# A change to a kernel

A Trainium2 kernel in raw Bass for eight cores. Each change is traced through the code before it is run; then its result is given, and at the end why.

## The inputs

From the reference program:

~~~python
D_MODEL = 2048
BATCH = 4
SEQ = 2048
DEPTH = 1
DEC_BATCH = 128
DEC_SEQ = 1
RWKV_HEADS = 16
HEAD_SIZE = 64
RWKV_WIDTH = RWKV_HEADS * HEAD_SIZE
LORA_RANK = 64
LRU_WIDTH = 1024
LRU_BLOCKS = 16
LRU_BLOCK = LRU_WIDTH // LRU_BLOCKS
CONV_W = 4
LRU_C = 8.0
SHIFT_W = 3 * RWKV_WIDTH + 2 * LORA_RANK
IN_W = SHIFT_W + RWKV_WIDTH + 2 * LRU_WIDTH + 2 * D_MODEL
RMS_EPS = 1e-6
GN_EPS = 1e-5 * HEAD_SIZE
def setup_inputs(seed: int = 0) -> dict:
    key = jax.random.key(seed)
    ks = jax.random.split(key, 32)
    f32 = jnp.float32
    L = DEPTH
    def nrm(k, shape, scale):
        return jax.random.normal(k, shape, f32) * scale
    a_c = jax.random.uniform(ks[26], (L, LRU_WIDTH), f32, minval=0.9, maxval=0.999)
    a_base = a_c ** (1.0 / LRU_C)
    lru_lambda = jnp.log(a_base) - jnp.log1p(-a_base)
    return {
        "x_prompt": nrm(ks[0], (BATCH, SEQ, D_MODEL), 1.0),
        "x_sample": nrm(ks[1], (DEC_BATCH, DEC_SEQ, D_MODEL), 1.0),
        "state_shift": nrm(ks[2], (L, DEC_BATCH, SHIFT_W), 1.0),
        "state_wkv": nrm(ks[3], (L, DEC_BATCH, RWKV_HEADS, HEAD_SIZE, HEAD_SIZE), 0.3),
        "state_conv": nrm(ks[4], (L, DEC_BATCH, CONV_W - 1, LRU_WIDTH), 1.0),
        "state_lru": nrm(ks[5], (L, DEC_BATCH, LRU_WIDTH), 0.5),
        "norm_g": 1.0 + nrm(ks[6], (L, D_MODEL), 0.02),
        "w_in": nrm(ks[7], (L, D_MODEL, IN_W), D_MODEL ** -0.5),
        "rwkv_mu": jax.random.uniform(ks[8], (L, SHIFT_W), f32),
        "w_decay0": jax.random.uniform(ks[9], (L, RWKV_WIDTH), f32, minval=-5.0, maxval=-0.5),
        "w_decay_up": nrm(ks[10], (L, LORA_RANK, RWKV_WIDTH), 0.5 * LORA_RANK ** -0.5),
        "w_iclr0": nrm(ks[11], (L, RWKV_WIDTH), 0.3),
        "w_iclr_up": nrm(ks[12], (L, LORA_RANK, RWKV_WIDTH), LORA_RANK ** -0.5),
        "k_k": 0.85 + nrm(ks[13], (L, RWKV_WIDTH), 0.05),
        "k_a": 1.0 + nrm(ks[14], (L, RWKV_WIDTH), 0.05),
        "r_k": nrm(ks[15], (L, RWKV_HEADS, HEAD_SIZE), 0.1),
        "ln_x_g": 1.0 + nrm(ks[16], (L, RWKV_WIDTH), 0.02),
        "ln_x_b": nrm(ks[17], (L, RWKV_WIDTH), 0.02),
        "w_out_rwkv": nrm(ks[18], (L, RWKV_WIDTH, D_MODEL), RWKV_WIDTH ** -0.5),
        "conv_w": nrm(ks[19], (L, CONV_W, LRU_WIDTH), CONV_W ** -0.5),
        "conv_b": nrm(ks[20], (L, LRU_WIDTH), 0.02),
        "lru_gx_w": nrm(ks[21], (L, LRU_BLOCKS, LRU_BLOCK, LRU_BLOCK), LRU_BLOCK ** -0.5),
        "lru_gx_b": nrm(ks[22], (L, LRU_WIDTH), 0.02),
        "lru_ga_w": nrm(ks[23], (L, LRU_BLOCKS, LRU_BLOCK, LRU_BLOCK), LRU_BLOCK ** -0.5),
        "lru_ga_b": nrm(ks[24], (L, LRU_WIDTH), 0.02),
        "lru_lambda": lru_lambda,
        "w_out_lru": nrm(ks[25], (L, LRU_WIDTH, D_MODEL), LRU_WIDTH ** -0.5),
        "w_out": nrm(ks[27], (L, D_MODEL, D_MODEL), D_MODEL ** -0.5),
        "final_norm_g": 1.0 + nrm(ks[28], (D_MODEL,), 0.02),
    }
~~~

## The kernel

This version passes the check below. Parts that the changes do not touch are left out, as marked.

~~~python
import numpy as np
import concourse.bass as bass
import concourse.mybir as mybir
from concourse.bass_utils import run_bass_kernel_spmd
F32 = mybir.dt.float32
BF16 = mybir.dt.bfloat16
AF = mybir.ActivationFunctionType
ALU = mybir.AluOpType
AX = mybir.AxisListType
NCORES = 8
D = 2048
CW = 1024
INW = 10368
SHW = 3200
PT = 512
NS = 16
NCOL = PT + NS
NCH = 8
G0, MU0, WD0, WI0, KK0, KA0, RK0, LG0, LB0, CW0, CB0, GXB0, GAB0, LAM0, NPV = (
    0, 16, 41, 49, 57, 65, 73, 81, 89, 97, 129, 137, 145, 153, 161)
DSC = 0.6065306597126334
ROWS = [slice(0, 64), slice(64, 128)]
FULL = [False, False, True, True]
SAMP = [False, False, False, True]
RINGS = {"z": [0, 1], "m": [3, 4], "p": [2, 5, 6], "c": [7], "mz": [0, 1, 2], "my": [4, 5, 6], "ms": [3, 7]}
NW = 6
NWO = 11
TILES = [8, 0, 1, 2, 3, 4, 5, 6, 7]
def unit(n):
    return n // 16 * 2 + n % 2, n % 16 // 2
class Plan:
    def __init__(self):
        self.steps = []
        self.order = {"P": [], "A": [], "D": []}
        self.bank = {}
        self.fills = [0] * 8
        self.turn = dict.fromkeys(RINGS, 0)
        self.blocks = []
        self.block = {}
        self.last = []
        self.num = {}
        self.count = {}
    def fix(self, key, b):
        self.bank.setdefault(key, []).append((b, self.fills[b]))
        self.fills[b] += 1
    def take(self, key, name, n=1):
        for _ in range(n):
            self.fix(key, RINGS[name][self.turn[name] % len(RINGS[name])])
            self.turn[name] += 1
    def use(self, name, where, key):
        if name not in self.block:
            self.block[name] = len(self.blocks)
            self.blocks.append((name, where))
            self.last.append(key)
        self.last[self.block[name]] = key
    def weights(self, st):
        k, p = st[:2]
        if k in COLUMN and st[-1] == 0:
            self.use((k, p // 2) + st[2:-1], COLUMN[k] + (st[3] * 8 if k == "z" else 0) + st[2], st[:-1])
        elif k == "z24":
            self.use((k, p // 2), 24, st)
    def add(self, *st):
        k = st[0]
        self.num[st] = self.count[k] = self.count.get(k, -1) + 1
        if k in ("mz", "my"):
            self.take(st, k, 2)
            self.take(st, "ms")
            if k == "mz":
                self.use(st, 49 + st[2] * 16 + st[1], st)
        elif k == "ot":
            self.take(st, "ms")
        elif k == "fo":
            for cg in range(4):
                self.fix(st, self.num[st] % 2 * 4 + cg)
        self.steps.append(st)
        for x in self.order.values():
            x.append(st)
COLUMN = {"z": 0, "rg": 25, "lz": 33, "lg": 41}
WEIGHT = {"z": 2, "rg": 2, "lz": 2, "lg": 2, "h": 1.5, "g": 1.5, "y": 2, "kks": 2, "bos": 2, "pm": 3, "pv": 3, "lora": 1,
          "sb": 3}
LANES = {"xs": (1.0, 13.0), "z0": (-2.0, -1.64), "lora0": (-1.61, -1.561), "kk0": (-1.501, -1.154), "cl0": (-1.354, -1.305), "kkr0": (-1.305, -1.256), "av0": (-1.256, -1.158), "ex0": (-1.158, -1.06), "a0": (-1.0, -0.7), "t0": (-0.7, -0.288), "t40": (-0.288, -0.205), "t50": (-0.205, -0.164), "ta0": (-0.164, -0.081), "pp0": (-0.081, -0.04), "h0": (-0.2, 0.94), "lz0": (-0.23, 0.0), "lc0": (0.34, 0.39), "la0": (0.53, 0.585), "lh0": (0.585, 0.64), "z1": (-2.0, -1.67), "lora1": (-1.55, -1.512), "kk1": (-1.512, -1.399), "cl1": (-1.399, -1.362), "kkr1": (-1.362, -1.324), "av1": (-1.324, -1.248), "bo1": (-1.248, -1.105), "ex1": (-1.135, -1.06), "a1": (-1.03, -0.663), "t1": (-0.663, -0.297), "t41": (-0.297, -0.223), "t51": (-0.223, -0.187), "ta1": (-0.187, -0.113), "pp1": (-0.113, -0.077), "rt1": (-0.077, -0.04), "h1": (-0.2, 0.745), "y1": (0.745, 0.94), "sb1": (1.21, 1.535), "pm1": (1.535, 1.596), "rg1": (1.596, 1.758), "pv1": (1.758, 1.819), "pn1": (1.839, 1.88), "lg1": (0.6, 0.87), "lz1": (-0.23, 0.0), "lc1": (0.34, 0.45), "la1": (0.53, 0.585), "lh1": (0.585, 0.64), "lb0": (0.17, 0.17), "lb1": (0.17, 0.17)}
def lane(steps, name, n):
    first, last = LANES[name + str(unit(n)[0] // 2)]
    w = [0 if st[0] in ("sh", "rs", "lc", "lo") else WEIGHT.get(st[0], 1) for st in steps]
    out, done, mid = [], 0, first
    for st, v in zip(steps, w):
        mid = first + (last - first) * (done + v / 2) / max(sum(w), 1) if v else mid
        out.append((n + mid, st))
        done += v
    return out
def quarters(*key):
    return [key + (q,) for q in range(4)]
def unit_steps(n):
    p, hp = unit(n)
    full = FULL[p]
    gs = range(2) if full else range(1)
    z = []
    for g in range(3) if full else (1, 2):
        z += quarters("z", p, hp, g) + [("sh", p, hp, g)]
    a = [("am", p, hp, 1, g) for g in gs] + [("y1", p, hp)] + [("am", p, hp, 0, g) for g in gs] + [("qa", p, hp)]
    a += [("lx", p, hp, 0, 0), ("ly", p, hp, 0), ("tk", p, hp, 0), ("tk", p, hp, 1)]
    t = []
    for lev in range(1, 4):
        t += [("lx", p, hp, lev, 0), ("lx", p, hp, lev, 1), ("ly", p, hp, lev)]
        if lev == 1:
            t.append(("wv", p, hp))
    parts = {
        "z": z, "lora": [("lora", p, hp)], "kk": [("kk", p, hp), ("kks", p, hp)], "cl": [("cl", p, hp)],
        "kkr": [("kkr", p, hp)], "av": [("av", p, hp), ("km", p, hp)], "ex": [("ex", p, hp), ("b2", p, hp)], "a": a, "t": t,
        "t4": [("ly", p, hp, 4), ("lx", p, hp, 4, 0)], "t5": [("lx", p, hp, 5, 0)],
        "ta": [("ta", p, hp, 0), ("ta", p, hp, 1)], "pp": [("pp", p, hp)],
        "h": [("h0", p, hp), ("g", p, hp)] + [("h", p, hp, ch) for ch in range(NCH)],
        "lz": quarters("lz", p, hp) + [("lc", p, hp)], "lb": [("lb", p, hp)], "lc": [("lgate", p, hp)], "la": [("la", p, hp)], "lh": [("lh", p, hp)]}
    if full:
        parts.update({
            "bo": [("bo", p, hp), ("bos", p, hp)], "rt": [("rt", p, hp)], "y": [("y", p, hp), ("ye", p, hp)],
            "pm": [("pm", p, hp)], "rg": quarters("rg", p, hp) + [("rs", p, hp)], "pv": [("pv", p, hp)],
            "pn": [("pn", p, hp), ("po", p, hp)], "lg": quarters("lg", p, hp) + [("lo", p, hp)]})
    if SAMP[p]:
        parts["sb"] = [("sb", p, hp, i) for i in range(5)] + [("sy", p, hp)]
    out = []
    for name, steps in parts.items():
        out += lane(steps, name, n)
    return out
def xstage(p):
    return [("x", p, t) for t in range(4)] + [("xt", p, k) for k in range(16)]
class Work:
    def __init__(self, us, after, banks):
        self.us, self.after, self.banks = us, after, banks
        self.place = self.start = self.end = None
def worklist():
    w = {}
    def op(st, engine, us, *after, banks=()):
        w[st, engine] = Work(us, list(after), list(banks))
# ... lines 135 to 149 left out
        st = ("z24", p)
        last = [(st, "D")]
# ... lines 152 to 163 left out
        def of(k, *rest, back=0):
            return (k,) + (unit(n - back) if n >= back else ("-", n)) + rest
        def projection(k, g, done):
            for q in range(4):
                st = of(k, *g, q)
                banks = []
                if q == 0:
                    banks.append(("z", 1, 1, done[:1]))
                if q == 3 and (samp or k == "z" and g == (0,) and p == 2):
                    banks.append(("m", 1, 1, done[-1:]))
                op(st, "P", 0.9 + 0.6 * len(banks) * (q == 3), (of(k, *g, q - 1), "P"), (("z24", p), "P"), banks=banks)
        def pe(st, us, engine, us2, *after, ring="p", n=1, more=(), times=1):
            op(st, "P", us, *after, banks=[(ring, n, times, [(st, engine)])])
            op(st, engine, us2, (st, "P"), *more)
        done = [of("b2", back=1), "D"]
        done = tuple(done)
# ... lines 180 to 185 left out
        st = of("lora")
# ... lines 187 to 238 left out
        st = of("lc")
# ... lines 240 to 243 left out
        done = [(of("lgate"), "A")]
# ... lines 245 to 268 left out
            for i in range(5):
                st = of("sb", i)
                op(st, "G", 2, (of("b2"), "A") if i == 0 else (of("sb", i - 1), "P"), (("sb", 3, hp - 1, 4), "P"), (("xts", 3), "D"))
                op(st, "P", 0.6, (st, "G"), banks=[("p", 2, 1, [(st, "D")])])
                op(st, "D", 1.4 if i == 1 else 2.7, (st, "P"), (of("sb", i - 1), "D"), (("sy", 3, hp - 1), "S"))
            op(of("sy"), "S", 8, (of("sb", 4), "D"))
    return w
AHEAD, HOP = 0.3, 0.15
def planned():
    plan = Plan()
    z0 = LANES["z0"][0]
    rows = [(-9 + i / 32, st) for i, st in enumerate(xstage(0) + [("z24", 0), ("zl", 0)])]
    rows += [(z0 + i / 32, st) for i, st in enumerate(xstage(1) + [("z24", 1), ("zl", 1)] + [("st", i) for i in range(5)])]
    xs = xstage(2) + xstage(3) + [("x", 3, 4), ("xts", 3)]
    rows += [(LANES["xs"][0] + (LANES["xs"][1] - LANES["xs"][0]) * i / len(xs), st) for i, st in enumerate(xs)]
    rows += [(13.6, ("z24", 2)), (13.6, ("zl", 2)), (13.9, ("z24", 3)), (13.9, ("zl", 3))]
    for n in range(32):
        rows += unit_steps(n)
    work = worklist()
    waiting = {e: {} for e in "PADGS"}
    begun = {}
    for place, st in sorted(rows, key=lambda row: row[0]):
        plan.num[st] = plan.count[st[0]] = plan.count.get(st[0], -1) + 1
        begun[st] = None
        for e in "PADGS":
# ... lines 294 to 299 left out
        x.banks = [(ring, n, times, [work[e] for e in empty]) for ring, n, times, empty in x.banks]
    free = dict.fromkeys("PADGS", 0.0)
    held = {}
    def empty(ring, now):
        return [b for b in RINGS[ring] if all(e.end is not None and e.end + HOP <= now for e in held.get(b, ()))]
    now = 0.0
    while any(waiting.values()):
        front = min(q[0].place for kinds in waiting.values() for q in kinds.values())
        idle = True
        for e, kinds in waiting.items():
# ... lines 310 to 331 left out
            for ring, n, times, by in best.banks:
                own = empty(ring, now)[:n]
                for b in own:
                    held[b] = by
                taken[ring] = own, times
            if taken:
                key = st[:-1] if st[0] in COLUMN else ("g",) + st[1:3] if st[0] == "h" else st
                if len(taken) == 2 and st[0] == "lgate":
                    for b, c in zip(taken["p"][0], taken["m"][0]):
                        plan.fix(key, b)
                        plan.fix(key, c)
                else:
                    for own, times in taken.values():
# ... lines 345 to 353 left out
        if idle:
            now = min([x for x in list(free.values()) if x > now] + [a.end + HOP for a in work.values()
                                                                    if a.end is not None and a.end + HOP > now + 1e-9])
    plan.steps = sorted(begun, key=lambda st: (begun[st] is None, begun[st]))
    plan.add("fence")
    for j in range(16):
        for st in (("mz", j, 0), ("mz", j, 1), ("my", j, 0), ("my", j, 1)):
            plan.add(*st)
        if j:
            plan.add("ot", j - 1)
    for t in TILES:
        plan.add("fo", t)
    return plan
def build():
    nc = bass.Bass("TRN2", target_bir_lowering=False)
    plan = planned()
    pe, act, dve, pool, sp = nc.tensor, nc.scalar, nc.vector, nc.gpsimd, nc.sync
    def din(name, shape):
        return nc.dram_tensor(name, shape, F32, kind="ExternalInput").ap()
    def dout(name, shape):
        return nc.dram_tensor(name, shape, F32, kind="ExternalOutput").ap()
# ... lines 375 to 402 left out
    def sb(name, shape, dt):
        return nc.sbuf_tensor("s_" + name, shape, dt).__enter__()
    pb = [nc.psum_tensor("pb%d" % i, [128, 512], F32).__enter__() for i in range(8)]
# ... lines 406 to 423 left out
    GXW = sb("GXW", [128, 8, 64], BF16)
    GAW = sb("GAW", [128, 8, 64], BF16)
# ... lines 426 to 442 left out
    SA = sb("SA", [128, NS], F32)
    hlast = sb("hlast", [128, 16, 1], BF16)
    LW = sb("LW", [128, 2 * PT + NS], BF16)
    hTB = sb("hTB", [128, 16, 2 * PT + NS], BF16)
    HA = sb("HA", [128, 16, 2 * PT + NS], BF16)
    hTA = HA
    ORT, OGT = HA[:, 0:8, :], HA[:, 8:16, :]
    HT = [hTA, hTB]
    WB = [sb("WB%d" % i, [128, 16, 128], BF16) for i in range(NW)]
    AN = 25344
    ARENA = sb("ARENA", [128, AN], F32)
    at = [0]
    def carve(nbytes, dt=F32):
        o = at[0]
        at[0] += nbytes // 4
        assert at[0] <= AN, at[0]
        x = ARENA[:, o:o + nbytes // 4]
        return x if dt == F32 else x.bitcast(BF16)
    def blocks(nbytes, *shape):
        x = carve(nbytes, BF16)
        if len(shape) == 2:
            return x.rearrange("p (c l) -> p c l", l=shape[1])
        return x.rearrange("p (w c l) -> p w c l", c=shape[1], l=shape[2])
    xn = carve(4 * D * 2, BF16).rearrange("p (t d) -> p t d", t=4)
    XT0 = carve(D * 4)
    end = at[0]
    at[0] = 0
# ... lines 470 to 472 left out
    DG = carve(NS * 64 * 2, BF16)
    BONb = [carve(NCOL * 2, BF16) for _ in range(4)]
    RTP = [blocks(1024, NCH, 64) for _ in range(2)]
    assert at[0] <= end
    at[0] = end
    Rt, Kt, Vt, CL, AI, KM, T2, T1 = [carve(NCOL * 4) for _ in range(8)]
    RKV = [Rt, Kt, Vt]
    EPt = carve(NCH * 65 * 4).rearrange("p (c l) -> p c l", l=65)
    lru0 = at[0]
    XP, XC, GX, GA, E2t, SG = [carve(NCOL * 4) for _ in range(6)]
    XT1 = ARENA[:, lru0:lru0 + D]
    XS = carve(NS * 4)
    XCB = carve(NCOL * 2, BF16)
    ARP = [blocks(2048, NCH, 128) for _ in range(2)]
    KTP, BTP, VBP = [[blocks(1024, NCH, 64) for _ in range(2)] for _ in range(3)]
    states = at[0]
    TOKP = [blocks(3072, 3, NCH, 64) for _ in range(2)]
    AW = blocks(2048, 2, NCH, 64)
    MSKP = [blocks(2048, 2, NCH, 64) for _ in range(2)]
    MSBP = [blocks(2048, 2, NCH, 64) for _ in range(2)]
    XQ = [blocks(2048, 2, NCH, 64) for _ in range(2)]
    YL = [blocks(1024, NCH, 64) for _ in range(2)]
    TAUP = [blocks(2048, 2, NCH, 64) for _ in range(2)]
    PTP = [blocks(1024, NCH, 64) for _ in range(2)]
    HBP = [blocks((NCH + 1) * 128, NCH + 1, 64) for _ in range(2)]
    HD = [carve(64 * 4) for _ in range(2)]
    STIN = [ARENA[0:NS, states + o:states + o + w] for o, w in ((0, SHW), (SHW, 3072), (SHW + 3072, 1024))]
    at[0] = 0
    MT = carve(16 * (2 * PT + NS) * 2, BF16).rearrange("p (j c) -> p j c", j=16)
    WOB = [[blocks(2048, 8, 128) for _ in range(2)] for _ in range(2)]
    GT = [[carve(PT * 4) for _ in range(2)] + [carve(NS * 4)] for _ in range(2)]
    STG = [carve(PT * 4) for _ in range(2)]
    JUNK = [WOB[q // 2][q % 2].rearrange("p a b -> p (a b)").bitcast(F32) for q in range(4)]
    WOUT = [carve(D * 2, BF16) for _ in range(NWO)]
    hflat = hTB[:].rearrange("p a b -> p (a b)").bitcast(F32)
    OUTB = [hflat[:, i * D:(i + 1) * D] for i in range(3)]
    FG = hflat[:, 3 * D:4 * D]
    def pv(off, i):
        return pvec[:, off + i:off + i + 1]
    def c3(t):
        return t[:, 0:PT].rearrange("p (c l) -> p c l", l=64)
    sems = {}
    def s(name):
        if name not in sems:
            sems[name] = nc.alloc_semaphore(name=name)
        return sems[name]
    def room(key, i=0):
        b, u = plan.bank[key][i]
        return s("done%d" % b), u
    def fill(key, i=0):
        return s("full%d" % plan.bank[key][i][0])
    def filled(key, i=0):
        b, u = plan.bank[key][i]
        return s("full%d" % b), u + 1
    def empty(key, i=0):
        return s("done%d" % plan.bank[key][i][0])
    def emptied(key, i=0):
        b, u = plan.bank[key][i]
        return s("done%d" % b), u + 1
    def num(*st):
        return plan.num[st]
    def ps(key, i=0):
        return pb[plan.bank[key][i][0]]
    def nu(p, hp):
        return p // 2 * 16 + hp * 2 + p % 2
    def fu(p, hp):
        return nu(p, hp) - 16
    def before(p, hp, k):
        return unit(nu(p, hp) - k)
    def ocols(p):
        return slice(p % 2 * PT, p % 2 * PT + width(p))
    def parts(p):
        return [slice(0, PT), slice(PT, NCOL)] if SAMP[p] else [slice(0, PT)]
    def width(p):
        return NCOL if SAMP[p] else PT
    def plan_am(p, hp, x):
        return [("am", p, hp, x, g) for g in (range(2) if FULL[p] else range(1))]
    def wslot(k):
        return WB[k % NW]
    def cols(p):
        return slice(p % 2 * PT, p % 2 * PT + PT)
# ... lines 554 to 558 left out
        def load(k):
            if k >= NW:
                pool.wait_ge(*filled(plan.last[k - NW], -1))
            if k < len(plan.blocks):
                where = w_in[plan.blocks[k][1]]
            else:
                where = wout_d[NWO + k - len(plan.blocks)]
            pool.dma_start(out=wslot(k)[:].rearrange("p a b -> p (a b)"), in_=where).then_inc(s("wb%d" % (k % NW)), 16)
        def load_branches(j):
            for i in range(2):
                if j >= 2:
                    pool.wait_ge(*filled(("my", j - 2, i), -1))
                pool.dma_start(out=WOB[j % 2][i].rearrange("p a b -> p (a b)"), in_=(worw_d, wolru_d)[i][j]).then_inc(
                    s("ab%d%d" % (j % 2, i)), 16)
            if 2 <= j < 2 + NWO:
                pool.dma_start(out=WOUT[j - 2], in_=wout_d[j - 2]).then_inc(s("ld_wo"), 16)
# ... lines 575 to 596 left out
        after = {}
# ... lines 598 to 600 left out
        for st in plan.steps:
# ... lines 602 to 625 left out
    for st in plan.steps:
# ... lines 627 to 630 left out
    STP = [(0, 0, 16), (0, 16, 9), (1, 0, 16), (1, 16, 8), (2, 0, 8)]
    OT = [[(shcP[0][:], 25), (hcar[:], 8)], [(convc[:, q, :], 8) for q in range(3)]]
# ... lines 633 to 635 left out
    def ot_dst(i):
        if i < 11:
            g = (i - 4) * 512
            return o_shs[:, g:min(g + 512, SHW)]
        g = (i - 11) % 2 * 512
        return o_lrus[:, g:g + 512] if i < 13 else o_convs[:, 2, g:g + 512]
# ... lines 642 to 645 left out
    def out_load(i):
        t = TILES[i]
        if t < 8:
            sp.dma_start(out=OUTB[i % 3], in_=xrows[2 + t // 4][t % 4 * 128:(t % 4 + 1) * 128, :]).then_inc(
                s("ld_ob%d" % (i % 3)), 16)
        else:
            sp.dma_start(out=OUTB[i % 3][0:NS, :], in_=xs_d[:, :]).then_inc(s("ld_ob%d" % (i % 3)), 16)
    def program_sp():
        sp.dma_start(out=pvec[:], in_=pvec_d[:, :]).then_inc(s("ld_pvec"), 16)
        sp.dma_start(out=flag[:], in_=flag_d[:, :]).then_inc(s("ld_flag"), 16)
        for st in plan.steps:
# ... lines 657 to 709 left out
            elif k == "fo":
                i, t = num(*st), st[1]
                if i == 0:
                    sp.wait_ge(*filled(("mz", 15, 1), -1))
                    sp.dma_start(out=FG, in_=fng_d.partition_broadcast(128)).then_inc(s("ld_fg"), 16)
                    for ii in range(3):
# ... lines 716 to 734 left out
    def program_pe():
        def ready(name):
            kb = plan.block[name]
            pe.wait_ge(s("wb%d" % (kb % NW)), 16 * (kb // NW + 1))
            return wslot(kb)
        def samples(key, i, wt, rhs, kcs=16):
            pe.wait_ge(*room(key, i))
            for kc in range(kcs):
                x = pe.matmul(ps(key, i)[:, 0:NS], lhsT=wt[:, kc, :], rhs=rhs[:, kc, 2 * PT:2 * PT + NS], start=(kc == 0),
                              stop=(kc == kcs - 1))
            x.then_inc(fill(key, i), 1)
        def head_sums(key, p, src, mat):
            for i, c in enumerate(parts(p)):
                pe.wait_ge(*room(key, i))
                pe.matmul(ps(key, i)[:, 0:c.stop - c.start], lhsT=mat[:], rhs=src[:, c], start=True,
                          stop=True).then_inc(fill(key, i), 1)
        def both(n=NCH, first=0):
            return [(ch, ROWS[h2]) for ch in range(first, first + n) for h2 in range(2)]
        pe.wait_ge(s("setup"), 1)
        for st in plan.order["P"]:
            k = st[0]
            p = st[1] if len(st) > 1 and k not in ("mz", "my", "ot", "fo", "st") else 0
            full = FULL[p]
            n = nu(p, st[2]) if len(st) > 2 and k not in ("mz", "my") else 0
            u = n % 2
            AR, KT, BT, VB, TOK, MSK, MSB, TAU, PT_, RT, HB = [x[u] for x in (
                ARP, KTP, BTP, VBP, TOKP, MSKP, MSBP, TAUP, PTP, RTP, HBP)]
            if k == "fence":
                pe.drain().then_inc(s("fence"), 1)
                pe.wait_ge(s("fence"), 3)
            elif k == "xt":
                kk = st[2]
                if kk == 0:
                    pe.wait_ge(s("xn"), num("x", p, 3) + 1)
                pe.wait_ge(*room(st))
                pv_ = ps(st)[:].bitcast(BF16)
                for t in range(4):
                    i = pe.transpose(pv_[:, t * 128:(t + 1) * 128], xn[:, t, kk * 128:(kk + 1) * 128], ident_b[:])
                i.then_inc(fill(st), 1)
            elif k == "xts":
                pe.wait_ge(s("xn"), 17)
                pe.wait_ge(*room(st))
                pv_ = ps(st)[:].bitcast(BF16)
                for kk in range(16):
# ... lines 779 to 781 left out
            elif k == "st":
                i = st[1]
                src, g0, m = STP[i]
                pe.wait_ge(s("ld_st%d" % src), 16)
                pe.wait_ge(*room(st))
                for q in range(m):
                    x = pe.transpose(ps(st)[:, q * NS:(q + 1) * NS], STIN[src][:, (g0 + q) * 128:(g0 + q + 1) * 128],
                                     ident_f[0:NS, 0:NS])
                x.then_inc(fill(st), 1)
            elif k == "z24":
                pe.wait_ge(*emptied(("xt", p, 15)))
                if p == 3:
                    pe.wait_ge(*emptied(("xts", 3)))
                wt = ready((k, p // 2))
                pe.wait_ge(*room(st))
                for kc in range(16):
                    i = pe.matmul(ps(st)[:, 0:PT], lhsT=wt[:, kc, :], rhs=HT[p // 2][:, kc, cols(p)], start=(kc == 0),
# ... lines 799 to 965 left out
            elif k == "y":
                pe.wait_ge(s("hb"), 7 * n + 7)
                pe.wait_ge(*emptied(("rt", p, st[2])))
                pe.wait_ge(*room(st))
                for ch, r in both():
                    o = ps(st)[r, ch * 64:(ch + 1) * 64]
# ... lines 972 to 975 left out
            elif k == "sb":
                hp, i5 = st[2:]
                pe.wait_ge(s("dg"), 5 * hp + i5 + 1)
                for hf in range(2):
                    pe.wait_ge(*room(st, hf))
                    pe.matmul(ps(st, hf)[:, 0:512], lhsT=ones_b[:], rhs=DG[:, hf * 512:(hf + 1) * 512], start=True,
                              stop=True).then_inc(fill(st, hf), 1)
# ... lines 983 to 990 left out
            elif k == "lgate":
# ... lines 992 to 998 left out
                for gw in (GXW, GAW):
                    for c in parts(p):
                        pe.wait_ge(*room(st, m))
                        for r in ROWS:
                            i = pe.matmul(ps(st, m)[r, 0:c.stop - c.start], lhsT=gw[r, lb, :], rhs=XCB[r, c], start=True,
                                          stop=True)
                        i.then_inc(fill(st, m), 1)
                        m += 1
            elif k == "mz":
                wt = ready(st)
                for h in range(2):
                    pe.wait_ge(*room(st, h))
                    for kc in range(16):
                        i = pe.matmul(ps(st, h)[:, 0:PT], lhsT=wt[:, kc, :], rhs=hTB[:, kc, cols(h)], start=(kc == 0),
                                      stop=(kc == 15))
                    i.then_inc(fill(st, h), 1)
                samples(st, 2, wt, hTB)
            elif k == "my":
                j, i2 = st[1:]
                src, wt = (ORT, OGT)[i2], WOB[j % 2][i2]
                pe.wait_ge(s("ab%d%d" % (j % 2, i2)), 16 * (j // 2 + 1))
                for h in range(2):
                    pe.wait_ge(*room(st, h))
                    for kc in range(8):
                        i = pe.matmul(ps(st, h)[:, 0:PT], lhsT=wt[:, kc, :], rhs=src[:, kc, cols(h)], start=(kc == 0),
# ... lines 1024 to 1026 left out
            elif k == "ot":
                pe.wait_ge(*room(st))
                for q, (src, m) in enumerate(OT[st[1]]):
                    i = pe.transpose(ps(st)[0:m, q * 128:(q + 1) * 128], src, ident_f[:])
                i.then_inc(fill(st), 1)
            elif k == "fo":
                t = st[1]
                m = 128 if t < 8 else NS
                if num(*st) == 0:
                    pe.wait_ge(s("mt"), 48)
                    pe.wait_ge(s("ld_wo"), 16 * NWO)
                for cg in range(4):
                    pe.wait_ge(*room(st, cg))
                    for j in range(16):
                        kb = len(plan.blocks) + j - NWO
# ... lines 1042 to 1047 left out
    def program_act():
        act.wait_ge(s("ld_pvec"), 16)
        act.activation(out=tq1[:], in_=pvec[:, LAM0:LAM0 + 8], func=AF.Exp, scale=-1.0).then_inc(s("lam"), 1)
        act.wait_ge(s("lam"), 2)
        act.activation(out=tq1[:], in_=tq2[:], func=AF.Ln).then_inc(s("lam"), 1)
        act.wait_ge(s("setup"), 1)
        for st in plan.order["A"]:
            k = st[0]
            p = st[1] if len(st) > 1 and k not in ("mz", "my", "ot", "fo", "st") else 0
            full, samp, ncol = FULL[p], SAMP[p], width(p)
            n = nu(p, st[2]) if len(st) > 2 and k not in ("mz", "my") else 0
            u = n % 2
            if k == "fence":
                act.drain().then_inc(s("fence"), 1)
                act.wait_ge(s("fence"), 3)
            elif k == "x":
                t, xi = st[2], num(*st)
# ... lines 1065 to 1072 left out
                act.activation(out=dst[0:m, :], in_=src[0:m, :], func=AF.Square,
                               accum_out=ssq[0:m, c:c + 1]).then_inc(s("xs"), 1)
                act.wait_ge(s("xs"), xi + 1)
                act.activation(out=tq1[0:m, c:c + 1], in_=ssq[0:m, c:c + 1], func=AF.Ln, scale=1.0 / D,
                               bias=xeps[0:m, 0:1]).then_inc(s("xl"), 1)
# ... lines 1078 to 1082 left out
            elif k in ("z24", "sh"):
# ... lines 1084 to 1086 left out
                if k == "sh" and n:
                    act.wait_ge(s("b2d"), n)
                    if samp and st[2]:
                        act.wait_ge(s("smp"), st[2])
                if k == "z24" and p >= 2:
                    act.wait_ge(*filled(("lora", p - 2, 7), -1))
# ... lines 1093 to 1140 left out
            elif k == "b2":
# ... lines 1142 to 1146 left out
                if samp:
                    SMP = SMP2[:, hp % 3]
# ... lines 1149 to 1239 left out
            elif k == "lb":
                lb = st[2]
                if n:
                    act.wait_ge(*filled(("lgate",) + before(p, lb, 1), -1))
                act.wait_ge(s("conv"), n + 1)
                if samp:
# ... lines 1246 to 1280 left out
                    act.wait_ge(s("og"), n - 16)
                key = ("lg",) + st[1:]
                for i, c in enumerate(parts(p)):
                    act.wait_ge(*filled(key, i))
                    x = act.activation(out=SG[:, c], in_=ps(key, i)[:, 0:c.stop - c.start], func=AF.Sigmoid)
                x.then_inc(s("sg"), 1)
            elif k == "mz":
                j, i2 = st[1:]
                for h in range(3):
                    w = PT if h < 2 else NS
                    act.wait_ge(*filled(st, h))
                    if j:
                        act.wait_ge(s("mt"), 3 * (j - 1) + h + 1)
                    act.activation(out=GT[i2][h], in_=ps(st, h)[:, 0:w], func=AF.Sigmoid).then_inc(empty(st, h), 1)
            elif k == "fo":
                i = num(*st)
                m = 128 if st[1] < 8 else NS
                for cg in range(4):
                    act.wait_ge(*emptied(st, cg))
                    x = act.activation(out=JUNK[cg][0:m, :], in_=OUTB[i % 3][0:m, cg * 512:(cg + 1) * 512], func=AF.Square,
# ... lines 1301 to 1308 left out
    def program_dve():
# ... lines 1310 to 1341 left out
        dve.memset(hcar[:], 0.0)
        dve.drain().then_inc(s("setup"), 1)
        dve.wait_ge(s("setup"), 1)
        cvn = 0
        for st in plan.order["D"]:
            k = st[0]
            p = st[1] if len(st) > 1 and k not in ("mz", "my", "ot", "fo", "st") else 0
            full, samp, ncol = FULL[p], SAMP[p], width(p)
            n = nu(p, st[2]) if len(st) > 2 and k not in ("mz", "my") else 0
            u = n % 2
            AR, MSK, MSB, HB = ARP[u], MSKP[u], MSBP[u], HBP[u]
            if k == "fence":
                dve.wait_ge(s("o_wkvs"), 16 * 8)
                dve.drain().then_inc(s("fence"), 1)
                dve.wait_ge(s("fence"), 3)
# ... lines 1357 to 1385 left out
            elif k in ("z24", "sh"):
# ... lines 1387 to 1394 left out
                if k == "sh" and st[3] == 2:
                    VB = VBP[u].rearrange("p c l -> p (c l)")
# ... lines 1397 to 1420 left out
                    dve.tensor_copy(out=VB, in_=Vt[:, 0:PT]).then_inc(s("vb"), 1)
# ... lines 1422 to 1465 left out
                dve.tensor_tensor(out=KTP[u], in0=c3(KM), in1=c3(CL), op=ALU.mult).then_inc(s("b2d"), 1)
# ... lines 1467 to 1532 left out
            elif k == "sb":
                hp, i5 = st[2:]
                SMP = SMP2[:, hp % 3]
# ... lines 1536 to 1662 left out
                    s("og"), 1)
            elif k == "my":
                j, i2 = st[1:]
                for h in range(3):
                    w, c = (PT, cols(h)) if h < 2 else (NS, slice(2 * PT, 2 * PT + NS))
                    dve.wait_ge(*filled(st, h))
                    dve.wait_ge(*emptied(("mz", j, i2), h))
                    dve.tensor_tensor(out=GT[i2][h], in0=ps(st, h)[:, 0:w], in1=GT[i2][h], op=ALU.mult).then_inc(
                        empty(st, h), 1)
                    if i2:
                        dve.wait_ge(*emptied(("my", j, 0), h))
                        dve.wait_ge(*emptied(st, h))
                        dve.tensor_tensor(out=MT[:, j, c], in0=GT[0][h], in1=GT[1][h], op=ALU.add).then_inc(s("mt"), 1)
            elif k == "ot":
                i = st[1]
                x = STG[i % 2]
                if stg_before[i]:
                    dve.wait_ge(s("o_stg%d" % (i % 2)), 16 * stg_before[i])
                dve.wait_ge(*filled(st))
# ... lines 1682 to 1713 left out
_CACHE = {}
def _pvec(inp):
    def colz(v):
        v = np.asarray(v, np.float32).reshape(-1)
        return v.reshape(-1, 128).T
    parts = [colz(inp["norm_g"][0]), colz(inp["rwkv_mu"][0]), colz(inp["w_decay0"][0]), colz(inp["w_iclr0"][0]),
             colz(inp["k_k"][0]), colz(inp["k_a"][0]), colz(inp["r_k"][0]), colz(inp["ln_x_g"][0]),
             colz(inp["ln_x_b"][0]), colz(inp["conv_w"][0]), colz(inp["conv_b"][0]), colz(inp["lru_gx_b"][0]),
             colz(inp["lru_ga_b"][0]), colz(inp["lru_lambda"][0])]
    pv = np.ascontiguousarray(np.concatenate(parts, axis=1), dtype=np.float32)
    assert pv.shape == (128, NPV), pv.shape
    return pv
def _blocks(w, rows, cols):
    w = np.asarray(w, np.float32)
    a, b = w.shape[0] // (rows * 128), w.shape[1] // cols
    w = w.reshape(a, rows, 128, b, cols).transpose(0, 3, 2, 1, 4)
    return np.ascontiguousarray(w.reshape(a, b, 128, rows * cols))
def kernel(**inp):
# ... lines 1732 to 1758 left out
    R = res.results
# ... lines 1760 to 1773 left out
~~~

## The check

Each version is built for the chip and then run in the instruction-level simulator with its race detector on. The run must end, and the outputs must be finite and agree with the reference within bounds. A version can fail by a data race, a semaphore race, a deadlock, NaN or inf, wrong values, a read of memory that it has not written, or a refusal by the build. The simulator fills memory that was never written with NaN and refuses most reads of bytes that still belong to an earlier tile.

## Change 1, to the kernel above

~~~diff
--- before.py
+++ after.py
@@ -24,7 +24,8 @@
 SAMP = [False, False, False, True]
 RINGS = {"z": [0, 1], "m": [3, 4], "p": [2, 5, 6], "c": [7], "mz": [0, 1, 2], "my": [4, 5, 6], "ms": [3, 7]}
 NW = 6
-NWO = 11
+NWO = 10
+EARLY = 2
 TILES = [8, 0, 1, 2, 3, 4, 5, 6, 7]
 def unit(n):
     return n // 16 * 2 + n % 2, n % 16 // 2
@@ -59,6 +60,8 @@
             self.use((k, p // 2) + st[2:-1], COLUMN[k] + (st[3] * 8 if k == "z" else 0) + st[2], st[:-1])
         elif k == "z24":
             self.use((k, p // 2), 24, st)
+        elif k == "ez":
+            self.use(st[:3], 49 + st[2] * 16 + st[1], st[:3] + (2,))
     def add(self, *st):
         k = st[0]
         self.num[st] = self.count[k] = self.count.get(k, -1) + 1
@@ -78,7 +81,7 @@
 COLUMN = {"z": 0, "rg": 25, "lz": 33, "lg": 41}
 WEIGHT = {"z": 2, "rg": 2, "lz": 2, "lg": 2, "h": 1.5, "g": 1.5, "y": 2, "kks": 2, "bos": 2, "pm": 3, "pv": 3, "lora": 1,
           "sb": 3}
-LANES = {"xs": (1.0, 13.0), "z0": (-2.0, -1.64), "lora0": (-1.61, -1.561), "kk0": (-1.501, -1.154), "cl0": (-1.354, -1.305), "kkr0": (-1.305, -1.256), "av0": (-1.256, -1.158), "ex0": (-1.158, -1.06), "a0": (-1.0, -0.7), "t0": (-0.7, -0.288), "t40": (-0.288, -0.205), "t50": (-0.205, -0.164), "ta0": (-0.164, -0.081), "pp0": (-0.081, -0.04), "h0": (-0.2, 0.94), "lz0": (-0.23, 0.0), "lc0": (0.34, 0.39), "la0": (0.53, 0.585), "lh0": (0.585, 0.64), "z1": (-2.0, -1.67), "lora1": (-1.55, -1.512), "kk1": (-1.512, -1.399), "cl1": (-1.399, -1.362), "kkr1": (-1.362, -1.324), "av1": (-1.324, -1.248), "bo1": (-1.248, -1.105), "ex1": (-1.135, -1.06), "a1": (-1.03, -0.663), "t1": (-0.663, -0.297), "t41": (-0.297, -0.223), "t51": (-0.223, -0.187), "ta1": (-0.187, -0.113), "pp1": (-0.113, -0.077), "rt1": (-0.077, -0.04), "h1": (-0.2, 0.745), "y1": (0.745, 0.94), "sb1": (1.21, 1.535), "pm1": (1.535, 1.596), "rg1": (1.596, 1.758), "pv1": (1.758, 1.819), "pn1": (1.839, 1.88), "lg1": (0.6, 0.87), "lz1": (-0.23, 0.0), "lc1": (0.34, 0.45), "la1": (0.53, 0.585), "lh1": (0.585, 0.64), "lb0": (0.17, 0.17), "lb1": (0.17, 0.17)}
+LANES = {"ez": (31.0, 33.0), "xs": (1.0, 13.0), "z0": (-2.0, -1.64), "lora0": (-1.61, -1.561), "kk0": (-1.501, -1.154), "cl0": (-1.354, -1.305), "kkr0": (-1.305, -1.256), "av0": (-1.256, -1.158), "ex0": (-1.158, -1.06), "a0": (-1.0, -0.7), "t0": (-0.7, -0.288), "t40": (-0.288, -0.205), "t50": (-0.205, -0.164), "ta0": (-0.164, -0.081), "pp0": (-0.081, -0.04), "h0": (-0.2, 0.94), "lz0": (-0.23, 0.0), "lc0": (0.34, 0.39), "la0": (0.53, 0.585), "lh0": (0.585, 0.64), "z1": (-2.0, -1.67), "lora1": (-1.55, -1.512), "kk1": (-1.512, -1.399), "cl1": (-1.399, -1.362), "kkr1": (-1.362, -1.324), "av1": (-1.324, -1.248), "bo1": (-1.248, -1.105), "ex1": (-1.135, -1.06), "a1": (-1.03, -0.663), "t1": (-0.663, -0.297), "t41": (-0.297, -0.223), "t51": (-0.223, -0.187), "ta1": (-0.187, -0.113), "pp1": (-0.113, -0.077), "rt1": (-0.077, -0.04), "h1": (-0.2, 0.745), "y1": (0.745, 0.94), "sb1": (1.21, 1.535), "pm1": (1.535, 1.596), "rg1": (1.596, 1.758), "pv1": (1.758, 1.819), "pn1": (1.839, 1.88), "lg1": (0.6, 0.87), "lz1": (-0.23, 0.0), "lc1": (0.34, 0.45), "la1": (0.53, 0.585), "lh1": (0.585, 0.64), "lb0": (0.17, 0.17), "lb1": (0.17, 0.17)}
 def lane(steps, name, n):
     first, last = LANES[name + str(unit(n)[0] // 2)]
     w = [0 if st[0] in ("sh", "rs", "lc", "lo") else WEIGHT.get(st[0], 1) for st in steps]
@@ -272,7 +275,19 @@
                 op(st, "P", 0.6, (st, "G"), banks=[("p", 2, 1, [(st, "D")])])
                 op(st, "D", 1.4 if i == 1 else 2.7, (st, "P"), (of("sb", i - 1), "D"), (("sy", 3, hp - 1), "S"))
             op(of("sy"), "S", 8, (of("sb", 4), "D"))
+    before = ("b2", 3, 7)
+    for st in gate_steps():
+        key = st[:4]
+        done = [(key + (3,) if len(st) == 5 else st, "A")]
+        banks = [] if st[-1] and len(st) == 5 else [("z" if len(st) == 5 else "m", 1, 1, done)]
+        op(st, "P", 1.6 if len(st) == 5 else 0.9, (before, "P"), (("xts", 3), "D"), banks=banks)
+        if done[0][0] == st:
+            op(st, "A", 0.5 if len(st) == 5 else 0.2, (st, "P"), (("b2", 3, 7), "D"), (("b2", 3, 7), "A"), (("bos", 3, 7), "D"))
+        before = st
     return w
+def gate_steps():
+    return [("ez", j, i) + x for j in range(EARLY) for i in range(2)
+            for x in [(h, q) for h in range(2) for q in range(4)] + [(2,)]]
 AHEAD, HOP = 0.3, 0.15
 def planned():
     plan = Plan()
@@ -284,6 +299,8 @@
     rows += [(13.6, ("z24", 2)), (13.6, ("zl", 2)), (13.9, ("z24", 3)), (13.9, ("zl", 3))]
     for n in range(32):
         rows += unit_steps(n)
+    gates, (first, last) = gate_steps(), LANES["ez"]
+    rows += [(first + (last - first) * i / len(gates), st) for i, st in enumerate(gates)]
     work = worklist()
     waiting = {e: {} for e in "PADGS"}
     begun = {}
@@ -335,7 +352,7 @@
                     held[b] = by
                 taken[ring] = own, times
             if taken:
-                key = st[:-1] if st[0] in COLUMN else ("g",) + st[1:3] if st[0] == "h" else st
+                key = st[:-1] if st[0] in COLUMN else ("g",) + st[1:3] if st[0] == "h" else st[:4] if st[0] == "ez" else st
                 if len(taken) == 2 and st[0] == "lgate":
                     for b, c in zip(taken["p"][0], taken["m"][0]):
                         plan.fix(key, b)
@@ -357,8 +374,12 @@
     plan.steps = sorted(begun, key=lambda st: (begun[st] is None, begun[st]))
     plan.add("fence")
     for j in range(16):
-        for st in (("mz", j, 0), ("mz", j, 1), ("my", j, 0), ("my", j, 1)):
-            plan.add(*st)
+        if j + EARLY < 16:
+            plan.add("mz", j + EARLY, 0)
+        plan.add("my", j, 0)
+        plan.add("my", j, 1)
+        if j + EARLY < 16:
+            plan.add("mz", j + EARLY, 1)
         if j:
             plan.add("ot", j - 1)
     for t in TILES:
@@ -477,6 +498,7 @@
     at[0] = end
     Rt, Kt, Vt, CL, AI, KM, T2, T1 = [carve(NCOL * 4) for _ in range(8)]
     RKV = [Rt, Kt, Vt]
+    elem = at[0]
     EPt = carve(NCH * 65 * 4).rearrange("p (c l) -> p c l", l=65)
     lru0 = at[0]
     XP, XC, GX, GA, E2t, SG = [carve(NCOL * 4) for _ in range(6)]
@@ -498,12 +520,15 @@
     HD = [carve(64 * 4) for _ in range(2)]
     STIN = [ARENA[0:NS, states + o:states + o + w] for o, w in ((0, SHW), (SHW, 3072), (SHW + 3072, 1024))]
     at[0] = 0
+    WOUT = [carve(D * 2, BF16) for _ in range(6)]
+    assert at[0] == end
+    GT = [[[carve(PT * 4) for _ in range(2)] + [carve(NS * 4)] for _ in range(2)] for _ in range(EARLY)]
+    assert at[0] <= elem
     MT = carve(16 * (2 * PT + NS) * 2, BF16).rearrange("p (j c) -> p j c", j=16)
     WOB = [[blocks(2048, 8, 128) for _ in range(2)] for _ in range(2)]
-    GT = [[carve(PT * 4) for _ in range(2)] + [carve(NS * 4)] for _ in range(2)]
-    STG = [carve(PT * 4) for _ in range(2)]
+    STG = [carve(PT * 4), LW[:].bitcast(F32)[:, 0:PT]]
     JUNK = [WOB[q // 2][q % 2].rearrange("p a b -> p (a b)").bitcast(F32) for q in range(4)]
-    WOUT = [carve(D * 2, BF16) for _ in range(NWO)]
+    WOUT += [carve(D * 2, BF16) for _ in range(NWO - 6)]
     hflat = hTB[:].rearrange("p a b -> p (a b)").bitcast(F32)
     OUTB = [hflat[:, i * D:(i + 1) * D] for i in range(3)]
     FG = hflat[:, 3 * D:4 * D]
@@ -753,9 +778,9 @@
         pe.wait_ge(s("setup"), 1)
         for st in plan.order["P"]:
             k = st[0]
-            p = st[1] if len(st) > 1 and k not in ("mz", "my", "ot", "fo", "st") else 0
+            p = st[1] if len(st) > 1 and k not in ("ez", "mz", "my", "ot", "fo", "st") else 0
             full = FULL[p]
-            n = nu(p, st[2]) if len(st) > 2 and k not in ("mz", "my") else 0
+            n = nu(p, st[2]) if len(st) > 2 and k not in ("ez", "mz", "my") else 0
             u = n % 2
             AR, KT, BT, VB, TOK, MSK, MSB, TAU, PT_, RT, HB = [x[u] for x in (
                 ARP, KTP, BTP, VBP, TOKP, MSKP, MSBP, TAUP, PTP, RTP, HBP)]
@@ -1004,6 +1029,20 @@
                                           stop=True)
                         i.then_inc(fill(st, m), 1)
                         m += 1
+            elif k == "ez":
+                key = st[:4]
+                wt = ready(st[:3]) if st[3:] == (0, 0) else wslot(plan.block[st[:3]])
+                if st[3] == 2:
+                    samples(key, 0, wt, hTB)
+                else:
+                    h, q = st[3:]
+                    if q == 0:
+                        pe.wait_ge(*room(key))
+                    for kc in range(4 * q, 4 * q + 4):
+                        i = pe.matmul(ps(key)[:, 0:PT], lhsT=wt[:, kc, :], rhs=hTB[:, kc, cols(h)], start=(kc == 0),
+                                      stop=(kc == 15))
+                    if q == 3:
+                        i.then_inc(fill(key), 1)
             elif k == "mz":
                 wt = ready(st)
                 for h in range(2):
@@ -1053,9 +1092,9 @@
         act.wait_ge(s("setup"), 1)
         for st in plan.order["A"]:
             k = st[0]
-            p = st[1] if len(st) > 1 and k not in ("mz", "my", "ot", "fo", "st") else 0
+            p = st[1] if len(st) > 1 and k not in ("ez", "mz", "my", "ot", "fo", "st") else 0
             full, samp, ncol = FULL[p], SAMP[p], width(p)
-            n = nu(p, st[2]) if len(st) > 2 and k not in ("mz", "my") else 0
+            n = nu(p, st[2]) if len(st) > 2 and k not in ("ez", "mz", "my") else 0
             u = n % 2
             if k == "fence":
                 act.drain().then_inc(s("fence"), 1)
@@ -1284,14 +1323,24 @@
                     act.wait_ge(*filled(key, i))
                     x = act.activation(out=SG[:, c], in_=ps(key, i)[:, 0:c.stop - c.start], func=AF.Sigmoid)
                 x.then_inc(s("sg"), 1)
+            elif k == "ez":
+                j, i2, h = st[1:4]
+                key = st[:4]
+                if j == 0 and i2 == 0 and h == 0:
+                    act.wait_ge(s("b2d"), 32)
+                    act.wait_ge(s("smp"), 8)
+                    act.wait_ge(s("vb"), 16)
+                    for i in range(2):
+                        act.wait_ge(*emptied(("bos", 3, 7), i))
+                act.wait_ge(*filled(key))
+                act.activation(out=GT[j][i2][h], in_=ps(key)[:, 0:PT if h < 2 else NS], func=AF.Sigmoid).then_inc(empty(key), 1)
             elif k == "mz":
                 j, i2 = st[1:]
                 for h in range(3):
                     w = PT if h < 2 else NS
                     act.wait_ge(*filled(st, h))
-                    if j:
-                        act.wait_ge(s("mt"), 3 * (j - 1) + h + 1)
-                    act.activation(out=GT[i2][h], in_=ps(st, h)[:, 0:w], func=AF.Sigmoid).then_inc(empty(st, h), 1)
+                    act.wait_ge(s("mt"), 3 * (j - EARLY) + h + 1)
+                    act.activation(out=GT[j % EARLY][i2][h], in_=ps(st, h)[:, 0:w], func=AF.Sigmoid).then_inc(empty(st, h), 1)
             elif k == "fo":
                 i = num(*st)
                 m = 128 if st[1] < 8 else NS
@@ -1345,9 +1394,9 @@
         cvn = 0
         for st in plan.order["D"]:
             k = st[0]
-            p = st[1] if len(st) > 1 and k not in ("mz", "my", "ot", "fo", "st") else 0
+            p = st[1] if len(st) > 1 and k not in ("ez", "mz", "my", "ot", "fo", "st") else 0
             full, samp, ncol = FULL[p], SAMP[p], width(p)
-            n = nu(p, st[2]) if len(st) > 2 and k not in ("mz", "my") else 0
+            n = nu(p, st[2]) if len(st) > 2 and k not in ("ez", "mz", "my") else 0
             u = n % 2
             AR, MSK, MSB, HB = ARP[u], MSKP[u], MSBP[u], HBP[u]
             if k == "fence":
@@ -1666,13 +1715,14 @@
                 for h in range(3):
                     w, c = (PT, cols(h)) if h < 2 else (NS, slice(2 * PT, 2 * PT + NS))
                     dve.wait_ge(*filled(st, h))
-                    dve.wait_ge(*emptied(("mz", j, i2), h))
-                    dve.tensor_tensor(out=GT[i2][h], in0=ps(st, h)[:, 0:w], in1=GT[i2][h], op=ALU.mult).then_inc(
+                    dve.wait_ge(*(emptied(("ez", j, i2, h)) if j < EARLY else emptied(("mz", j, i2), h)))
+                    g = GT[j % EARLY]
+                    dve.tensor_tensor(out=g[i2][h], in0=ps(st, h)[:, 0:w], in1=g[i2][h], op=ALU.mult).then_inc(
                         empty(st, h), 1)
                     if i2:
                         dve.wait_ge(*emptied(("my", j, 0), h))
                         dve.wait_ge(*emptied(st, h))
-                        dve.tensor_tensor(out=MT[:, j, c], in0=GT[0][h], in1=GT[1][h], op=ALU.add).then_inc(s("mt"), 1)
+                        dve.tensor_tensor(out=MT[:, j, c], in0=g[0][h], in1=g[1][h], op=ALU.add).then_inc(s("mt"), 1)
             elif k == "ot":
                 i = st[1]
                 x = STG[i % 2]
~~~

### Trace

1. The diff, hunk by hunk.
 - `NWO` goes from 11 to 10 and `EARLY = 2` is new: resident output-weight count and number of early gate columns.
 - `weights` gets an `ez` branch: weight block `("ez", j, i)`, last key `("ez", j, i, 2)`.
 - `LANES` gains `"ez": (31.0, 33.0)`.
 - `worklist` and `gate_steps`: 36 steps, on rings `z` and `m`, engines P and A.
 - `planned`: rows for `ez`, bank key `st[:4]`.
 - After the fence: new order `mz(j+2,0)`, `my(j,0)`, `my(j,1)`, `mz(j+2,1)`, `ot(j-1)`. This touches rings `mz`, `my` and `ms`.
 - Arena: `elem`; six `WOUT` at 0; `GT` doubled and moved to `end`; `STG[1]` moved into `LW`; the other `WOUT` at the tail.
 - PE: `ez` branch. ACT: `ez` branch, and `mz` waits on `mt` at `3 * (j - EARLY) + h + 1`. DVE: `my` picks the gate by `j % EARLY`.
 - The tuples that guard `p` and `n` now name `ez` on all three engines.

2. Does the arena still fit? In words: `xn` is 4096 and `XT0` 2048, so `end` = 6144. Six `WOUT` of 1024 words reach 6144, so `assert at[0] == end` holds. `GT` is 4 × (512 + 512 + 16) = 4160, giving 10304; `elem` = 6144 + 8 × 528 = 10368, so the second assert holds. `MT` adds 8320 → 18624, `WOB` 2048 → 20672, `STG[0]` 512 → 21184, four `WOUT` 4096 → 25280. `AN` is 25344. It fits with 256 bytes left.

3. `STG[1]`: `LW` holds 1040 bf16 = 520 fp32 columns, and `[:, 0:PT]` takes 512. It is written only in `ot` on DVE, after the fence. In bounds.

4. Is the early `GT` write safe against `Rt`..`T1`? `GT[0][0]` covers words 6144–7183, that is `Rt`, `Kt` (to 7199), and so on up to `T1`. ACT waits `b2d` ≥ 32, `smp` ≥ 8, `vb` ≥ 16 and the emptying of `bos(3,7)`. `b2d` rises on the DVE op `dve.tensor_tensor(out=KTP[u], in0=c3(KM), in1=c3(CL)...)`, once per unit, and `sh` waits for `b2d` ≥ n, so 32 means the last unit. `smp` is waited as hp in `sh`, so 8 fits the eight sampled units. Any later reader of `T1` or `T2` is in lines left out. Nothing printed contradicts the waits.

5. Are `ez` operands legal? PE writes `ps(key)[:, 0:PT]`, one bank of 512 fp32, with `start` at kc 0 and `stop` at kc 15 across four steps. Other steps may interleave, but the bank is held until its `done` increments, so no second group opens in it. ACT reads PSUM and writes SBUF, which the Trainium skill allows. The increment on the q = 3 matmul covers the earlier quarters, since the skill states that matmuls complete in program order.

6. Weight slots: `load(k)` waits for `filled(plan.last[k - NW], -1)`. The key `("ez", j, i, 2)` is in `plan.bank` because `st[:4]` of that step is itself. The tail needs 16 − 10 = 6 blocks, equal to `NW`, and `kb = len(plan.blocks) + j - NWO` for j = 10..15 gives offsets 0..5, matching `wout_d[NWO + k - len(plan.blocks)]`. Which k are loaded is in lines left out.

7. The ACT wait in `mz`: for j = 2, i2 = 0, values are `mt` ≥ 1, 2, 3 for h = 0, 1, 2. `mt` rises only in `if i2:` of DVE `my`, three per j; PE's `wait_ge(s("mt"), 48)` = 16 × 3 agrees. So `mz(2,0)` h = 2 on ACT waits for the third add of `my(0,1)`. The gate buffer is then free, so the value is right for reuse. Question: `mz(2,0)` is now issued on PE before `my(0,0)` and `my(0,1)`; can those still finish while ACT holds the banks of `mz(2,0)`?

8. Banks by hand. Each `mz` and `my` does `self.take(st, k, 2)` then `self.take(st, "ms")`, with `"ms": [3, 7]`. Ring `ms` is turned only in `add`; the printed planner fixes its own banks by key. First trip, j = 0:
 - `mz(2,0)`: h = 0, 1 on banks 0, 1; sample on 3.
 - `my(0,0)`: 4, 5; sample on 7.
 - `my(0,1)`: 6, 4; sample on 3.
 - `mz(2,1)`: 2, 0; sample on 7.
 The samples of `mz(2,0)` and `my(0,1)` share bank 3, consecutive fills. The starting parity of the ring does not matter: they are two takes apart in a ring of two.

9. The main halves first. PE `my(0,1)` h = 0 uses bank 6, and h = 1 waits for bank 4, emptied by DVE `my(0,0)` h = 0, which needs only `ez(0,0,0)`. These go through, so `mt` reaches 2, and ACT empties `mz(2,0)` h = 0 and 1.

10. The samples. `room(key, i)` returns `done` of the bank and the fill number, so the fill of bank 3 for `my(0,1)` index 2 needs the previous fill, `mz(2,0)` index 2, emptied. PE's sample lines for `my` are left out (1024 to 1026), but the helper `samples` opens with `pe.wait_ge(*room(key, i))`, and DVE waits `filled(st, 2)`. The chain is:
 - PE `my(0,1)` sample waits for `done3` from ACT `mz(2,0)` h = 2.
 - ACT `mz(2,0)` h = 2 waits for `mt` ≥ 3.
 - `mt` 3 comes from DVE `my(0,1)` h = 2, after `dve.wait_ge(*filled(st, h))`.
 - That fill is the PE sample of `my(0,1)`.
 The cycle closes, with no other incrementer of `mt` or emptier of that fill.

11. Was this open before the diff? There the order was `mz(j,0)`, `mz(j,1)`, `my(j,0)`, `my(j,1)`, and the ACT wait named column j − 1, already complete on PE. The `mt` wait now names a `my` issued later than the `mz` that shares its bank. Later trips have the same distance: with `ot` there are five takes per j, but `mz(j+2,0)` and `my(j,1)` remain two apart.

12. Weighing: the cycle in step 10 holds on every schedule, since the order after the fence is fixed by `plan.add`. A race over `T1` or `T2` before the fence is only possible, and rests on lines left out. The forecast is that PE, ACT and DVE stop in the first column after the fence, with `mt` at 2.

Verdict before the run: it deadlocks (chance of passing: 3 in 100).

### Result

The version deadlocked.

~~~text
DeadlockException: Deadlock detected!
simulate(): machine quiescent with 5 timeline(s) still parked — deadlock:
  Core 0: PE waits for ACT, ACT waits for DVE, DVE waits for PE.
  Core 0: PE is stuck at I-24811 (EventSemaphore, just before kernel.py:768): done3 (Sem144) is 179 and must be >= 180. ACT I-31620 (Activation, kernel.py:1343) would add 1, but comes 1 instruction after I-31619, where ACT is stuck; 42 more instructions would add to it.
  Core 0: ACT is stuck at I-31619 (EventSemaphore, just before kernel.py:1343): mt (Sem178) is 2 and must be >= 3. DVE I-36993 (TensorTensor, kernel.py:1725) would add 1, but comes 5 instructions after I-36988, where DVE is stuck; 45 more instructions would add to it.
  Core 0: DVE is stuck at I-36988 (EventSemaphore, just before kernel.py:1720): full3 (Sem118) is 180 and must be >= 181. PE I-24819 (Matmult, kernel.py:768) would add 1, but comes 8 instructions after I-24811, where PE is stuck; 41 more instructions would add to it.
  Core 0: PL is stuck at I-322 (EventSemaphore, just before kernel.py:596): full3 (Sem118) is 180 and must be >= 181. PE I-24819 (Matmult, kernel.py:768) would add 1, but comes 8 instructions after I-24811, where PE is stuck; 41 more instructions would add to it.
  Core 0: SP is stuck at I-516 (EventSemaphore, just before kernel.py:721): done3 (Sem144) is 179 and must be >= 184. ACT I-31620 (Activation, kernel.py:1343) would add 1, but comes 1 instruction after I-31619, where ACT is stuck; 42 more instructions would add to it.
~~~

## Trying a fix

Step 10 found this cycle: `done3` 179 of 180 holds PE, `mt` 2 of 3 holds ACT, `full3` 180 of 181 holds DVE. A repair can stop `my(j,1)` refilling the sample bank of `mz(j+2,0)`; issuing `my(j,0)` first does, and keeps both early columns.

~~~diff
--- before.py
+++ after.py
@@ -375,7 +375,7 @@
     plan.add("fence")
     for j in range(16):
+        plan.add("my", j, 0)
         if j + EARLY < 16:
             plan.add("mz", j + EARLY, 0)
-        plan.add("my", j, 0)
         plan.add("my", j, 1)
         if j + EARLY < 16:
~~~

The sample of `my(j,1)` now reuses the bank of `my(j,0)`, which DVE empties without newer gates. `mz(j+2,1)` reuses that of `mz(j+2,0)`, whose `mt` count comes from `my(j,1)`, already issued. `ot` shifts the ring but not these distances, and bank fills and space totals stay. The risk is Pool's load order in left-out lines, and a fault after the first column that the stop hid. A pass is likely. Chance of passing: 85 in 100.

The patched version passed the check.

The run confirms that the new order ends the deadlock in the simulator; the patched version was not run on a chip. It cures the fault and gives up issuing `mz(j+2,0)` ahead of `my(j,0)`. "The sample of `my(j,1)` now reuses the bank of `my(j,0)`" fails for j = 14 and 15: no `mz` lies between, so the ring of two alternates. By the printed waits, issuing `mz(j+2,0)` after `my(j,1)` would also break the cycle (not run).

## Why change 1 failed

A bank may be refilled only once its emptier can run without the refilling step; that follows from `room`, the ring `"ms"` and ACT's `mt` wait. Before the change that wait named column j − 1, whose `my` PE had already issued.

On a chip the same semaphore waits could not be met. The Trainium skill's page on debugging hangs names unsatisfiable waits as a cause, so the chip would hang (not run).

The trace in hindsight. The forecast was right. Step 10 decided it, and steps 8 and 9 supplied the banks and the value of `mt`; all three hold.

Step 10 rested on left-out PE lines of `my`; the message settles them, since PE is stuck at a `samples` wait. Step 4's doubt about later readers of `T1` and `T2`, step 3's unprinted uses of `LW` and step 6's unprinted loads are not settled by this stop, but the patched version, which leaves those lines unchanged, passes the check.

To carry over. When a change issues one producer earlier than another that shares a bank ring, follow each reused bank to whoever empties it, and check that the emptier does not wait on a result of the step that is itself waiting for the bank, or of any step behind it on the same engine.
